# A change to a kernel

A Trainium2 kernel in raw Bass. Each change is traced through the code before it is run; then its result is given, and at the end why.

## The inputs

From the reference program:

~~~python
D_MODEL = 1024
BATCH = 1
SEQ = 512
DEPTH = 1
DEC_BATCH = 8
DEC_SEQ = 8
PAST_LEN = 1024
PAGE_SIZE = 128
HEAD_DIM = 64
ATTN_HEADS = 8
DILATED_GROUPS = ((128, 1), (512, 4), (2048, 16))
N_GROUPS = 3
ATTN_WIDTH = ATTN_HEADS * HEAD_DIM
RWKV_HEADS = 8
RWKV_WIDTH = RWKV_HEADS * HEAD_DIM
DECAY_LORA = 64
ICLR_LORA = 64
GATE_LORA = 128
D_FF = 2816
Q_BLOCK = 128
RMS_EPS = 1e-6
LN_X_EPS = 64e-5
ATTN_COLS = N_GROUPS * 3 * ATTN_WIDTH
SHIFT_SPLITS = (RWKV_WIDTH, 2 * RWKV_WIDTH, 3 * RWKV_WIDTH, 3 * RWKV_WIDTH + DECAY_LORA, 3 * RWKV_WIDTH + DECAY_LORA + ICLR_LORA)
SHIFT_COLS = 3 * RWKV_WIDTH + DECAY_LORA + ICLR_LORA + GATE_LORA
GATE_COLS = 2 * D_MODEL
IN_COLS = ATTN_COLS + SHIFT_COLS + GATE_COLS
kernel_name = 'hybrid_dilated_rwkv7_decoder_step'
~~~

The reference program's inputs, by name, type and shape:

~~~text
x_prompt: float32 [1, 512, 1024]
x_sample: float32 [8, 8, 1024]
cache_kv_w128: float32 [1, 8, 128, 2, 8, 64]
cache_kv_w512: float32 [1, 8, 512, 2, 8, 64]
cache_kv_w2048: float32 [1, 8, 1024, 2, 8, 64]
state_wkv: float32 [1, 8, 8, 64, 64]
state_shift: float32 [1, 8, 1792]
ffn1_norm: float32 [1, 1024]
ffn1_w_gate: float32 [1, 1024, 2816]
ffn1_w_up: float32 [1, 1024, 2816]
ffn1_w_down: float32 [1, 2816, 1024]
mix_norm: float32 [1, 1024]
w_in: float32 [1, 1024, 8448]
attn_q_norm: float32 [1, 3, 64]
attn_k_norm: float32 [1, 3, 64]
rwkv_mu: float32 [1, 1792]
rwkv_w0: float32 [1, 512]
rwkv_w_lora_up: float32 [1, 64, 512]
rwkv_a0: float32 [1, 512]
rwkv_a_lora_up: float32 [1, 64, 512]
rwkv_g_lora_up: float32 [1, 128, 512]
rwkv_k_k: float32 [1, 512]
rwkv_k_a: float32 [1, 512]
rwkv_r_k: float32 [1, 8, 64]
rwkv_ln_gain: float32 [1, 512]
rwkv_ln_bias: float32 [1, 512]
w_branch_attn: float32 [1, 512, 1024]
w_branch_rwkv: float32 [1, 512, 1024]
w_out: float32 [1, 1024, 1024]
ffn2_norm: float32 [1, 1024]
ffn2_w_gate: float32 [1, 1024, 2816]
ffn2_w_up: float32 [1, 1024, 2816]
ffn2_w_down: float32 [1, 2816, 1024]
~~~

## The kernel

This version passes the check below. Parts that the changes do not touch are left out, as marked.

~~~python
from contextlib import ExitStack
import numpy as np
import concourse.bass as bass
from concourse import mybir
F32 = mybir.dt.float32
F32R = mybir.dt.float32r
ALU = mybir.AluOpType
ACT = mybir.ActivationFunctionType
AX = mybir.AxisListType
D, FF = 1024, 2816
SEQ, DB, DS = 512, 8, 8
NS = DB * DS
NT = SEQ + NS
# ... lines 14 to 17 left out
CT = 4
# ... lines 19 to 23 left out
C0 = float(np.exp(-0.5))
# ... lines 25 to 28 left out
KOFF = (0, 320, 832)
NKEY = 1344
W8, W11 = KD * 128, HALF * 128
P_FFN1, P_RW, P_CT, P_ATT, P_MRG, P_OUT, P_FFN2 = 0, 30, 31, 45, 63, 67, 71
N_PAIR = 101
COLS = {}
_n = 0
for _name, _w in (("g1", 8), ("gm", 8), ("g2", 8), ("mu", 14), ("w0", 4), ("a0", 4), ("kk", 4), ("ka", 4), ("rk", 4),
                  ("lng", 4), ("lnb", 4), ("qg", 3), ("kg", 3), ("slp", 8), ("sls", 4), ("eps", 3), ("lnc", 4)):
    COLS[_name] = _n
    _n += _w
NPAR = _n
KCOL = {}
# ... lines 42 to 48 stand in the diff
CFIRST = 3 * 128
XL = KD // 2
PIECE = (15, 18, 16)
N_PIECE = 8 + 28 + 64
QKV_ORDER = ((0, 0), (1, 2), (2, 2), (1, 0), (2, 0), (0, 1), (1, 1), (2, 1), (0, 2))
AHEAD = 5
NORMS = (0, 3, 5, 4, 6, 7)
FILL = {"norm": 9, "tokens": (11, 1, 1, 0), "bonus": 2, "products": 3, "level": (3, 2, 2, 2, 2), "mv": 3, "xk": 2,
        "chunk": (1, 1, 1, 1, 1, 1, 1, 1), "tail": (3, 2)}
RW_UNITS = [("lora", 0, 0), ("lora", 0, 1)] + [("mix", 0, n) for n in range(3)]
for _ct in range(CT):
    RW_UNITS += [("gate", _ct, n) for n in range(3)] + [("mix", _ct + 1, n) for n in range(3) if _ct + 1 < CT] + [("gate", _ct, 3)]
LEVELS = ("m4", "m8", "m16", "m32", "m64")
NMASK = 512 + NKEY
def constants():
    c = np.zeros((128, NCONST), np.float32)
    def put(name, a):
        o, w = KCOL[name]
        c[:a.shape[0], o:o + w] = a
    def both(m):
        return np.concatenate([m[:64, :64], m[64:, 64:]])
    r = np.arange(128)
    t, s = r[:, None], r[None, :]
    put("ident", np.eye(128))
    put("ones", np.ones((128, 128)))
    put("bones", (t // 64 == s // 64))
    for b in (2, 4, 8, 16, 32, 64):
        m = (t // b == s // b) & (t % b >= b // 2) & (s % b < b // 2)
        put("m%d" % b, both(m))
        if b == 2:
            put("m2T", both(m.T))
    put("id2", (t % 64 == s[:, :64]))
    put("SU", both((t // CH == s // CH) & (t < s)))
    put("IU", (t // CH == s // CH) & (t <= s))
# ... lines 83 to 89 stand in the diff
    put("reset", np.broadcast_to(reset, (128, NT)))
    m = np.zeros((128, NMASK), np.float32)
    def negdist(dist, ok):
        return np.where(ok, -dist, NEG)
    res, sub = np.arange(128)[:, None] // 32, np.arange(128)[:, None] % 32
    key = np.arange(32)[None, :]
    for e in range(4):
        for g in (1, 2):
            d = 4 * (32 * e + sub - key)
            o = 256 - 64 * (e + 1) + 32 * (g - 1)
            m[:, o:o + 32] = negdist(d, (d >= 0) & (d % GROUPS[g][1] == 0) & (d <= GROUPS[g][0]))
    key = np.arange(128)[None, :]
    for o, back in ((256, 0), (384, 128)):
        d = back + 4 * sub + res - key
        m[:, o:o + 128] = negdist(d, (d >= 0) & (d <= 128))
    row = np.arange(128)
    b, tt = (row // 16)[:, None], (row % 8)[:, None]
    o = 512
    for g in range(3):
# ... lines 109 to 111 left out
        kb, kt = (np.arange(64) // 8)[None, :], (np.arange(64) % 8)[None, :]
# ... lines 113 to 115 left out
def sample_positions(g):
    p = np.arange(PASTS[g])
    return p if g < 2 else p[p % 16 < DS]
class Own:
    def __init__(self, eng, sem):
        self.eng, self.sem, self.base, self.k = eng, sem, 0, 0
    def __call__(self, ins):
        ins.then_inc(self.sem, 1)
# ... lines 124 to 126 left out
        self.saved, self.per = self.base + self.k, per
# ... lines 128 to 131 left out
class Drained:
    def __init__(self, eng):
        self.eng = eng
    def __call__(self, ins):
        self.eng.drain()
def build(nc, t):
    ctx = ExitStack()
    sems = {}
    def sem(name):
        if name not in sems:
            sems[name] = ctx.enter_context(nc.semaphore(name))
        return sems[name]
    def sb(c, name, shape, dt=F32):
        return c.enter_context(nc.sbuf_tensor(name, shape, dt))
    with ctx:
# ... lines 147 to 152 left out
        ps = ctx.enter_context(nc.psum_tensor("ps", [128, 8, 512], F32))
# ... lines 154 to 157 left out
        def K(name, rows=128):
            o, w = KCOL[name]
            return con[0:rows, o:o + w]
# ... lines 161 to 176 left out
        QKV = sb(ctx, "qkv", [128, 3, 3, NT])
        early = QKV[:, :, :, :].rearrange("p g k n -> p (g k n)")
        with ExitStack() as c:
            LR, LM, ZZ, XX, XT = ([sb(c, "%s%d" % (n, h), [128, 512]) for h in range(2)]
                                  for n in ("lraw", "lmask", "zz", "xx", "xt"))
            PR = [sb(c, "praw%d" % i, [128, NT]) for i in range(2)]
            UR, UK = sb(c, "u_r", [128, NT]), sb(c, "u_k", [128, NT])
            UW, UG = sb(c, "u_wa", [128, NT]), sb(c, "u_g", [128, NT])
            SW, AA, CC, CX = (sb(c, n, [128, NT]) for n in ("sw", "aa", "cum", "cumx"))
            EP, EM, TT = (sb(c, n, [128, NT]) for n in ("exp_p", "exp_m", "tmp"))
            FM = early[:, 0:5 * NT].rearrange("p (a n) -> p a n", a=5)
            KA, BH, KH, RH, UV = (FM[:, i] for i in range(5))
            TOK = sb(c, "tok", [128, 4, 4, 128])
# ... lines 190 to 195 left out
            SV, SVP = sb(c, "sv", [128, CT, 5, NS]), sb(c, "svp", [128, CT, DB])
            SH, SH0 = sb(c, "sh", [128, SHT, 9]), sb(c, "sh0", [128, SHT, DB])
            GL = sb(c, "gl", [128, 512])
        with ExitStack() as c:
# ... lines 200 to 202 left out
            VT, VR = sb(c, "vtok", [128, 4, 128]), sb(c, "vres", [128, 2, 4, 128])
            QP = sb(c, "qperm", [128, SEQ])
            VS = sb(c, "vsam", [64, 3, 128])
            PB = sb(c, "probs", [128, 2, 2, 512])
# ... lines 207 to 209 left out
            SPT = sb(c, "spt", [128, 12, 128])
            MSK, MSC = sb(c, "amask", [128, NMASK]), sb(c, "amask_scaled", [128, 2, 512])
            QB = sb(c, "qblk", [128, 3, DB, 32])
            QA = sb(c, "qall", [128, 3, 128])
            KV = [sb(c, "kv%d" % i, [128, 1152]) for i in range(DB)]
            OS = sb(c, "osam", [128, 256])
            ON = work[:, :, :].rearrange("p a n -> p (a n)")[:, 1792:2304].rearrange("p (n d) -> p n d", n=4)
# ... lines 217 to 222 left out
        SUU = flat(W1)[0:64]
        TOS = [a[0:64, 0:512] for a in (CC, CX, EM, EP)]
        SPREAD = [[a[0:64, 0:512] for a in p] for p in ((UR, UK), (PR[0], PR[1]))]
        SXK, SU0 = XK[:, 0:256], SW[:, 0:256]
        SST = TOK[:, :, :, :].rearrange("p a t n -> p a (t n)")
# ... lines 228 to 234 left out
        def load_unit(sp, P, par_, src, words):
            if not (isinstance(P, int) and P == 0):
                sp.wait_ge(lo_done, 2 * P - 1 + par_)
            sp.dma_start(w_raw[par_][:, 0:words], src).then_inc(loaded[par_], 16)
# ... lines 239 to 252 left out
        def unit_slice(par_, a_hi, a_lo, kw, k, nk, b):
            wk = slice(kw * 128, (kw + 1) * 128)
# ... lines 255 to 271 left out
        def rsqrt_act(own, src, ry, i):
            eps, n = ROOT[i]
            own(nc.scalar.activation(two(ry), src, ACT.Ln, bias=P1("eps", eps), scale=1.0 / n))
            nc.scalar.activation(ry, ry, ACT.Exp, scale=-0.5, bias=P1("lnc", i)).then_inc(sem("rsqrt_guess"), 1)
            own.eng.drain()
        def rsqrt_dve(own, dve, count, src, ry, rt, i):
# ... lines 278 to 280 left out
            nc.vector.scalar_tensor_tensor(two(rt), src, n * (RMS_EPS, KK_EPS, LN_EPS)[eps], two(rt), ALU.add, ALU.mult)\
# ... lines 282 to 291 left out
        NRT = (nrt_first[:, :], nrt[:, :], GI[0][:, 1, :])
        ACC = (None, nrt_first, mA)
        def add_square(dve, m, k):
            dve.wait_ge(sem("sq_ready"), 8 * m + k + 1)
            nc.vector.tensor_tensor(ACC[m][:, :], ACC[m][:, :], SQ[m][k % 2][:, :], ALU.add).then_inc(sem("sq_added"), 1)
            dve.drain()
        def sum_all(pe, m):
            pe.wait_ge(sem("sq_added"), 7 * m)
            for c in range(2):
                last = nc.tensor.matmul(ps[:, 4 + c, 0:HC], K("ones"), ACC[m][:, c * HC:(c + 1) * HC], start=True, stop=True)
            last.then_inc(sem("sq_summed"), 8)
        def square(act, m, k, q):
            out = SQ[m][q]
            if m:
                if k == 0:
                    out = ACC[m]
                elif k >= 3:
                    act.wait_ge(sem("sq_added"), 7 * (m - 1) + k - 2)
            elif k >= 2:
# ... lines 311 to 313 left out
        def sum_squares(pe, m, k, q, start=False, stop=False):
            pe.wait_ge(sem("sq_ready"), 8 * m + k + 1)
            for c in range(2):
                last = nc.tensor.matmul(ps[:, 4 + c, 0:HC], K("ones"), SQ[m][q][:, c * HC:(c + 1) * HC], start=start, stop=stop)
# ... lines 318 to 540 left out
        def rows_of(h):
            return slice(64 * h, 64 * h + 64)
        def tile_of(a, T, h):
            return a[64 * h:64 * h + 64, T * 128:(T + 1) * 128]
        def rwkv_pe(pe):
# ... lines 546 to 551 left out
            def fill(slices):
                nonlocal filled
                for _ in range(slices):
                    i, k = 5 + filled // KD, filled % KD
                    if i == len(RW_UNITS):
                        return
                    P, q = P_RW + i // 2, i % 2
                    if k == 0:
                        unit_wait(pe, P, q)
                    last = unit_slice(q, h_hi, h_lo, k, k, KD, 2 * q)
                    if k == KD - 1:
                        last.then_inc(unit_done, 1)
                    filled += 1
            for cc in range(2):
                for c2 in range(2):
# ... lines 567 to 688 left out
                    for h in range(2):
                        for T in range(4):
                            for e in range(2):
                                last = nc.tensor.matmul(ps[rows_of(e), 7, T * 128 + 64 * h:T * 128 + 64 * h + 64],
                                                        cols(XT[h])(T, e), MV[rows_of(e), T, rows_of(h)], start=True, stop=True)
# ... lines 694 to 696 left out
                    for T in range(4):
                        for e in range(2):
                            tok = slice(64 * e, 64 * e + 64)
# ... lines 700 to 703 left out
                    for e in range(2):
                        rows = rows_of(e)
                        for T in range(4):
                            for h in range(2):
                                o = ps[rows_of(h), IN_BANK[e], 64 * T:64 * T + 64]
                                nc.tensor.matmul(o, TOK[rows, 2, T, rows_of(h)], TOK[rows, 3, T, rows_of(h)], start=(T == 0),
                                                 stop=False, skip_group_check=True)
                                last = nc.tensor.matmul(o, TOK[rows, 1, T, rows_of(h)], W1[rows, T, rows_of(h)], start=False, stop=False,
                                                        skip_group_check=True)
# ... lines 713 to 715 left out
                    for ch in range(1, NCH):
                        e, T = ch % 2, ch // 2
                        pe.wait_ge(sem("st_ready"), 1 + NCH * ct + ch)
                        nc.tensor.matmul(ps[:, IN_BANK[e], 64 * T:64 * T + 64], GG[:, e, T, :], ST[:, ch, :], start=False, stop=True,
                                         skip_group_check=True).then_inc(sem("ds_done"), 1)
                        if ch == 1:
                            for h in range(2):
                                rows = rows_of(h)
                                for k in range(4):
                                    nc.tensor.matmul(ps[rows, 5, k * 128:(k + 1) * 128], TOK[:, 3, k, rows],
                                                     LM[h][:, k * 128:(k + 1) * 128], start=(k == 0), stop=False, skip_group_check=True)
                        for h in range(2):
                            rows = rows_of(h)
                            nc.tensor.matmul(ps[rows, 5, ch * 64:ch * 64 + 64], ST[rows, ch, :], RH[rows, ch * 64:ch * 64 + 64],
                                             start=False, stop=False, skip_group_check=True)
                        if ch in (1, 3):
# ... lines 732 to 734 left out
                            for k in range(4):
                                for h in range(2):
                                    last = nc.tensor.matmul(ps[rows_of(h), 6, 64 * k:64 * k + 64], TOK[rows_of(half), 0, k, rows_of(h)],
                                                            XT[h][rows_of(half), 64 * k:64 * k + 64], start=True, stop=True)
# ... lines 739 to 742 left out
                    for h in range(2):
                        for ch in range(NCH):
                            e, T = ch % 2, ch // 2
                            last = nc.tensor.matmul(ps[64 * e:64 * e + 64, 6 + h, 64 * T:64 * T + 64],
                                                    XK[rows_of(h), 256 * e + 64 * T:256 * e + 64 * T + 64], ST[rows_of(h), ch, :], start=True, stop=True)
                        last.then_inc(sem("u_done"), 1)
                    fill(FILL["tail"][0])
                    for h in range(2):
                        rows = rows_of(h)
                        pe.wait_ge(sem("u_ready"), 2 * ct + h + 1)
                        for T in range(4):
                            last = nc.tensor.matmul(ps[rows, 5, T * 128:(T + 1) * 128], UU[:, T, rows], LR[h][:, T * 128:(T + 1) * 128],
                                                    start=False, stop=True, skip_group_check=True)
# ... lines 756 to 758 left out
        def rwkv_act(act, own):
            def take(kind, ct, n):
# ... lines 761 to 768 left out
                nc.scalar.activation(SH[:, tile, :], PR[e % 2][:, SEQ - 1:NT:DS], ACT.Copy).then_inc(sem("shift_kept"), 1)
# ... lines 770 to 790 left out
            for cc in range(2):
                for c2 in range(2):
# ... lines 793 to 818 left out
                    nc.scalar.activation(SV[:, ct], FM[:, :, SEQ:NT], ACT.Copy)
                    nc.scalar.activation(SVP[:, ct], EP[:, SEQ + DS - 1:NT:DS], ACT.Copy).then_inc(sem("sv_kept"), 1)
# ... lines 821 to 862 left out
        def rwkv_dve(dve, own):
# ... lines 864 to 868 left out
            def mix(kind, ct, n, out):
# ... lines 870 to 875 left out
                s, so = (a[:, SEQ:NT].rearrange("p (b t) -> p b t", t=DS) for a in (p, out))
                V.tensor_tensor(so[:, :, 1:DS], s[:, :, 0:DS - 1], s[:, :, 1:DS], ALU.subtract)
                own(V.tensor_tensor(so[:, :, 0], SH0[:, tile, :], s[:, :, 0], ALU.subtract))
                V.scalar_tensor_tensor(out, out, mu, p[:, :], ALU.mult, ALU.add).then_inc(sem("mixed"), 1)
# ... lines 880 to 887 left out
            for cc in range(2):
                for c2 in range(2):
# ... lines 890 to 894 left out
                    own(V.tensor_tensor_scan(CC[:, :], K("reset"), SW[:, :], 0.0, ALU.mult, ALU.add))
# ... lines 896 to 898 left out
                    own(V.scalar_tensor_tensor(UK[:, :], BH, 1.0, UK[:, :], ALU.add, ALU.mult))
# ... lines 900 to 922 left out
                    def mask(name):
                        return K(name).unsqueeze(1).to_broadcast([128, 4, 64])
                    n_d = [0, 0]
                    def evac_d(h, ins):
                        ins.then_inc(sem("mat_d%d" % h), 1)
# ... lines 928 to 932 left out
                    for h in range(2):
# ... lines 934 to 937 left out
                        V.tensor_tensor(by_tile(XX[h][:, :]), by_tile(XX[h][:, :]), mask("id2"), ALU.add)
                        my(h)
                        V.tensor_tensor(by_tile(XT[h][:, :]), by_tile(XT[h][:, :]), mask("id2"), ALU.add)
# ... lines 941 to 943 left out
                    for lv in range(5):
                        n = 2 + 3 * lv
                        if lv < 4:
# ... lines 947 to 951 left out
                            for h in range(2):
# ... lines 953 to 957 left out
                                evac_d(h, V.tensor_tensor(XX[h][:, 0:256], XX[h][:, 0:256], ps[:, 4 + (2 * n + 2 + h) % 4, 0:256], ALU.add))
                                evac_d(h, V.tensor_tensor(XT[h][:, 0:256], XT[h][:, 0:256], ps[:, 4 + (2 * n + 4 + h) % 4, 0:256], ALU.add))
                        else:
                            for h in range(2):
                                dve.wait_ge(sem("mat_done%d" % h), NPROD * ct + n + 2)
                                my(h)
                                evac_d(h, V.tensor_tensor(XT[h][:, 0:256], XT[h][:, 0:256], ps[:, 4 + (2 * n + 2 + h) % 4, 0:256], ALU.add))
                    for n, out, m in ((NPROD - 3, ZZ, "SU"), (NPROD - 2, LR, "IU"), (NPROD - 1, LM, "IU")):
                        for h in range(2):
# ... lines 967 to 970 left out
                            else:
                                a, b = (v.rearrange("p (t n) -> p t n", t=4) for v in (a, b))
                                evac_d(h, V.tensor_tensor(a, b, K(m).unsqueeze(1).to_broadcast([128, 4, 128]), ALU.mult))
# ... lines 974 to 977 left out
                    for h in range(2):
                        rows = rows_of(h)
                        ins = V.tensor_tensor(GG[rows, :, :, rows], ps[rows, 5:7, :].rearrange("p e (t n) -> p e t n", n=128)[:, :, :, rows],
                                              K("id2")[rows].unsqueeze(1).unsqueeze(1).to_broadcast([64, 2, 4, DH]), ALU.add)
                    ins.then_inc(sem("gg_evac"), 1)
# ... lines 983 to 994 left out
                    for h in range(2):
                        dve.wait_ge(sem("u_done"), 2 * ct + h + 1)
                        V.tensor_tensor(UU[:, :, rows_of(h)], ps[:, 6 + h, 0:256].rearrange("p (t n) -> p t n", n=DH),
                                        W1[:, :, rows_of(h)], ALU.add).then_inc(sem("u_ready"), 1)
# ... lines 999 to 1003 left out
        HEADS = [(ct, h) for ct in range(CT) for h in range(2)]
        def hc(ct, h):
            return slice(128 * ct + 64 * h, 128 * ct + 64 * h + 64)
        def mc(ct, h):
            return slice(256 * h + 64 * ct, 256 * h + 64 * ct + 64)
        def ahead_pe(pe, of, state):
            def fill(slices):
                if of == CT:
                    return
                for _ in range(slices):
                    n, k = state[0] // KD, state[0] % KD
                    P, q = at_unit(of, n)
                    if k == 0:
                        unit_wait(pe, P, q)
                        if of or n:
                            Pb, qb = at_unit(of, n - 1)
                            pe.wait_ge(evac[qb], Pb + 1)
                    last = unit_slice(q, h_hi, h_lo, k, k, KD, FBANK)
                    if k == KD - 1:
                        last.then_inc(unit_done, 1)
                    state[0] += 1
            return fill
        def rwsam_pe(pe, fill):
            def heads(bank, lhs, rhs, where=mc):
                for ct, h in HEADS:
                    last = nc.tensor.matmul(ps[0:64, bank, where(ct, h)], lhs(ct, h), rhs(ct, h), start=True, stop=True)
                last.then_inc(sem("smat"), 1)
            def scores(bank, a, b):
                for ct, h in HEADS:
                    last = nc.tensor.matmul(ps[0:64, bank + h, 64 * ct:64 * ct + 64], SV[rows_of(h), ct, a, :], SV[rows_of(h), ct, b, :],
# ... lines 1034 to 1037 left out
            def tm(a):
                return lambda ct, h: a[:, hc(ct, h)]
            for i, a in enumerate((0, 1, 2, 4)):
                for ct in range(CT):
                    last = nc.tensor.transpose(ps[0:64, 4 + i, 128 * ct:128 * ct + 128], SV[:, ct, a, :], K("ident"))
# ... lines 1043 to 1062 left out
            scores(4, 1, 3)
            pe.wait_ge(sem("s_dve"), 1)
            scores(6, 2, 3)
            fill(2)
            pe.wait_ge(sem("s_dve"), 2)
            heads(2, mm(SMK), tm(TOS[3]), hc)
            pe.wait_ge(sem("s_dve"), 3)
            for ct, h in HEADS:
                last = nc.tensor.matmul(ps[rows_of(h), 5, 64 * ct:64 * ct + 64], TOS[0][:, hc(ct, h)], SXT[:, mc(ct, h)],
                                        start=True, stop=True)
            last.then_inc(sem("smat"), 1)
            fill(2)
            pe.wait_ge(sem("s_act"), 4)
# ... lines 1076 to 1086 stand in the diff
            for ct in range(CT):
                last = nc.tensor.transpose(ps[0:64, 7, 128 * ct:128 * ct + 128], SU0[:, 64 * ct:64 * ct + 64], K("ident"))
            last.then_inc(sem("smat"), 1)
            fill(2)
            pe.wait_ge(sem("s_dve"), 6)
            for h in range(2):
                for ct in range(CT):
# ... lines 1094 to 1113 stand in the diff
            act.wait_ge(unit_done, units_until(P, q))
            if of:
                if n in (1, 2):
                    act.wait_ge(sem("far_v_stored"), 16 * of)
                elif n >= AHEAD:
                    act.wait_ge(sem("kv_stored"), 32 * of)
            nc.scalar.activation(two(QKV[:, g, kind, :]), bank2(bank), ACT.Copy).then_inc(evac[q], 1)
            act.drain()
        def next_hi(act, of, n):
            P, q = at_unit(of, n)
            split_hi(act, P + 1, q, W8)
        def rwsam_act(act, own):
            def take(need, out, src):
                act.wait_ge(sem("smat"), need)
                nc.scalar.activation(out, src, ACT.Copy).then_inc(sem("s_act"), 1)
                act.drain()
            nc.scalar.preload_act_table_set("natural_log_exp_and_others")
            for i in range(2):
                act.wait_ge(sem("s_tr"), i + 1)
                nc.scalar.activation(TOS[i], ps[0:64, 4 + i, :], ACT.Copy).then_inc(sem("s_tok_a"), 1)
# ... lines 1134 to 1147 left out
            nc.scalar.activation(o_rw[:, :, SEQ:NT], ps[:, 4, 0:256].rearrange("p (c n) -> p c n", c=CT), ACT.Copy)\
                .then_inc(sem("o_new"), 1)
            act.drain()
            for ct in range(CT):
# ... lines 1152 to 1155 left out
                act.dma_start(t["wkv_s"][ct], SST[:, ct, :]).then_inc(sem("wkvs_stored"), 16)
        def rwsam_dve(dve, own):
            V = nc.vector
            def by_head(a):
                return a.rearrange("p (h n) -> p h n", h=8)
            def mask(name):
                return K(name, 64)[:, 0:64].unsqueeze(1).to_broadcast([64, 8, 64])
# ... lines 1163 to 1166 left out
            def mask4(name):
                return K(name, 64)[:, 0:64].unsqueeze(1).unsqueeze(1).to_broadcast([64, 2, CT, 64])
            for i in range(2, 4):
                dve.wait_ge(sem("s_tr"), i + 1)
                V.tensor_copy(TOS[i], ps[0:64, 4 + i, :]).then_inc(sem("s_tok_d"), 1)
# ... lines 1172 to 1175 left out
            own(V.tensor_tensor(by_head(SXX), by_head(SLR), mask("m2"), ALU.mult))
            V.tensor_tensor(by_head(SXX), by_head(SXX), mask("ident"), ALU.add)
            V.tensor_tensor(by_head(SXT), by_head(SXT), mask("ident"), ALU.add)
            V.tensor_tensor(by_head(SLM), by_head(SLR), mask("m4"), ALU.mult).then_inc(sem("s_inv"), 1)
# ... lines 1180 to 1182 left out
            V.tensor_tensor(SXX, SXX, ps[0:64, 7, :], ALU.add)
            V.tensor_tensor(SXT, SXT, ps[0:64, 4, :], ALU.add)
            V.tensor_tensor(by_head(SLM), by_head(SLR), mask("m8"), ALU.mult).then_inc(sem("s_inv"), 1)
# ... lines 1186 to 1188 left out
            V.tensor_tensor(SXT, SXT, ps[0:64, 7, :], ALU.add).then_inc(sem("s_dve"), 1)
# ... lines 1190 to 1192 left out
                V.tensor_tensor(by_pair(out), score_banks(2 + 2 * i), mask4(m), ALU.mult).then_inc(sem("s_dve"), 1)
                dve.drain()
            dve.wait_ge(sem("smat"), 12)
            V.tensor_copy(SXK, ps[:, 5, 0:256]).then_inc(sem("s_dve"), 1)
            dve.drain()
            dve.wait_ge(sem("smat"), 15)
            dve.wait_ge(sem("s_act"), 5)
            V.tensor_tensor(SUU, SW1, ps[0:64, 7, :], ALU.add).then_inc(sem("s_dve"), 1)
            dve.drain()
            dve.wait_ge(sem("s_dve"), 6)
            dve.wait_ge(sem("smat"), 16)
            dve.wait_ge(sem("s_tok_d"), 2)
            dve.wait_ge(sem("o_new"), 1)
# ... lines 1206 to 1227 stand in the diff
            dve.drain()
        FO, FS, FY, FT = (EP, UR), (EM, UK), (CX, AA), TT
        def rwout_pe(pe, fill):
            def mean(ct):
                if ct == 0:
                    pe.wait_ge(sem("o_sample"), 1)
                    pe.wait_ge(sem("s_new"), CT)
                else:
                    pe.wait_ge(sem("ln_centred"), ct)
                for c in range(2):
                    last = nc.tensor.matmul(ps[:, 4 + c, 0:HC], K("bones"), o_rw[:, ct, c * HC:(c + 1) * HC], start=True, stop=True)
                last.then_inc(sem("ln_mean"), 1)
            def var(ct):
# ... lines 1241 to 1243 left out
                for c in range(2):
                    last = nc.tensor.matmul(ps[:, 6 + c, 0:HC], K("bones"), FS[ct % 2][:, c * HC:(c + 1) * HC], start=True, stop=True)
# ... lines 1246 to 1283 left out
        def rwout_dve(dve, own):
            V = nc.vector
            def centre(ct):
# ... lines 1287 to 1289 left out
                V.scalar_tensor_tensor(two(FO[ct % 2][:, :]), bank2(4), -1.0 / DH, two(o_rw[:, ct, :]), ALU.mult, ALU.add)\
# ... lines 1291 to 1293 left out
            for ct in range(CT):
# ... lines 1295 to 1298 left out
                own(V.scalar_tensor_tensor(FT[:, :], FT[:, :], P1("lnb", ct), BN[:, ct, :], ALU.add, ALU.add))
# ... lines 1300 to 1305 left out
        SBANK, TBANK, OBANK, FBANK = (4, 5), (6, 7), (2, 3), 0
        SAMPLE_BANK = (7, 2, 3)
        OUT_T, SOUT, SOUT_T = 4, 5, 6
# ... lines 1309 to 1315 left out
        def cols_of(n):
            return slice(first_col(n), 384 if n == 0 else 512)
# ... lines 1318 to 1321 left out
        def att_pe(pe):
            for hp in range(CT):
# ... lines 1324 to 1335 left out
                def norm(i):
# ... lines 1337 to 1342 left out
                    elif i:
                        pe.wait_ge(sem("rsqrt_read"), RS_ATT + 6 * hp + (0, 1, 0, 2, 3, 4)[i])
                    for c in range(2):
                        last = nc.tensor.matmul(ps[:, b + c, 0:HC], K("bones"), asq[i % 2][:, c * HC:(c + 1) * HC], start=True, stop=True)
                    last.then_inc(sem("qk_norm"), 1)
                def turn_residues():
                    pe.wait_ge(sem("v_placed"), 2 * hp + 2)
                    pe.wait_ge(sem("so_evac"), 1 + hp)
                    for pair in range(2):
                        for res in range(4):
                            last = nc.tensor.transpose(ps[:, 6 + pair, 128 * res:128 * res + 128],
                                                       VP[:, res, 128 * pair:128 * pair + 128], K("ident"))
                    last.then_inc(sem("v_tr"), 1)
                def turn_values():
# ... lines 1357 to 1359 left out
                    for T in range(4):
                        nc.tensor.transpose(ps[:, 6, 128 * T:128 * T + 128], QKV[:, 0, 2, 128 * T:128 * T + 128], K("ident"))
                    for j in range(3):
                        last = nc.tensor.transpose(ps[0:64, 7, 128 * j:128 * j + 128], QKV[:, j, 2, SEQ:NT], K("ident"))
# ... lines 1364 to 1379 left out
                if True:
                    def sample_cached(g):
                        k0 = sum(CK[:g])
                        for e in range(2):
                            for i in range(4):
                                o = slice(32 * i, 32 * i + 32)
                                last = nc.tensor.matmul(ps[o, SAMPLE_BANK[g], 0:CK[g]], QB[:, g, 2 * i + e, :],
                                                        KV[4 * e + i][:, k0:k0 + CK[g]], start=(g > 0 and e == 0), stop=(e == 1),
                                                        skip_group_check=True)
# ... lines 1389 to 1391 left out
                    def sample_long():
# ... lines 1393 to 1395 left out
                        for i in range(DB):
# ... lines 1397 to 1399 left out
                    def sample_short():
                        pe.wait_ge(sem("v_evac"), 1 + 2 * hp + 2)
                        for g in range(3):
                            nc.tensor.matmul(ps[:, SAMPLE_BANK[0], 128 + 64 * g:192 + 64 * g], QA[:, g, :], QKV[:, g, 1, SEQ:NT],
                                             start=(g == 0), stop=False, skip_group_check=True)
                        sample_cached(0)
                    def scores(n):
# ... lines 1407 to 1411 left out
                        for back in range(min(n, 1) + 1):
                            k0 = 128 * (n - back)
                            for h in range(2):
                                r, o = rows_of(h), ps[:, SBANK[h], 256 + 128 * back:384 + 128 * back]
                                nc.tensor.matmul(o, QP[r, 128 * n:128 * n + 128], QKV[r, 0, 1, k0:k0 + 128], start=True, stop=True)
                        for g in (1, 2):
                            for res in range(4):
                                for h in range(2):
                                    r = rows_of(h)
# ... lines 1421 to 1425 left out
                    def turn(n):
                        for h in range(2):
# ... lines 1428 to 1432 left out
                            src = [PB[:, n % 2, h, 256 + 128 * back:384 + 128 * back] for back in range(min(n, 1) + 1)]
                            s0 = first_col(n)
                            for pair in range(n // 2 + 1):
                                src.append(PB[:, n % 2, h, s0 + 128 * pair:s0 + 128 * pair + 128])
                            for i, a in enumerate(src):
                                last = nc.tensor.transpose(ps[:, TBANK[h], 128 * i:128 * i + 128], a, K("ident"))
                            last.then_inc(sem("block_turned"), 1)
                    def mix(n):
# ... lines 1441 to 1445 left out
                        for h in range(2):
                            pe.wait_ge(sem("pt_copied%d" % h), 4 * hp + n + 1)
                            dh = slice(64 * h, 64 * h + 64)
                            ob = ps[:, OBANK[n % 2], dh]
                            for back in range(local):
                                nc.tensor.matmul(ob, PT[h][:, back, :], VT[:, n - back, dh], start=(h == 0 and back == 0), stop=False,
                                                 skip_group_check=True)
                            for pair in range(pairs):
                                w = 64 * min(2, n + 1 - 2 * pair)
                                for res in range(4):
                                    r = slice(32 * res, 32 * res + 32)
                                    last = nc.tensor.matmul(ps[r, OBANK[n % 2], dh], PT[h][0:w, local + pair, r],
                                                            VR[0:w, pair, res, dh], start=False, stop=(pair == pairs - 1),
                                                            skip_group_check=True)
# ... lines 1460 to 1465 left out
                    turn(0)
# ... lines 1467 to 1469 left out
                    turn(1)
# ... lines 1471 to 1473 left out
                    turn(2)
                    fill(2)
                    mix(2)
                    turn(3)
                    fill(6)
                    mix(3)
                    def sample_turn(tl):
                        if tl == 2:
                            pe.wait_ge(sem("spt_copied"), 3 * hp + 1)
                        for i in range(4):
                            c, w = STILES[4 * tl + i]
                            last = nc.tensor.transpose(ps[0:w, TBANK[tl % 2], 128 * i:128 * i + 128], SB[:, c:c + w], K("ident"))
# ... lines 1486 to 1493 left out
                    for n in range(4):
                        last = nc.tensor.transpose(ps[:, OUT_T, 128 * n:128 * n + 128], ON[:, n, :], K("ident"))
# ... lines 1496 to 1498 left out
                    for i in range(DB):
                        pe.wait_ge(sem("kv_in%d" % i), 16 * (2 * hp + 2))
                    for half in range(2):
                        def out_of(i):
                            return ps[32 * i:32 * i + 16, SOUT, 128 * half:128 * half + 128]
                        def rows(i):
                            return slice(16 * (4 * half + i), 16 * (4 * half + i) + 16)
# ... lines 1506 to 1519 left out
                    for e in range(2):
                        last = nc.tensor.transpose(ps[:, SOUT_T, 128 * e:128 * e + 128], OS[:, 128 * e:128 * e + 128], K("ident"))
# ... lines 1522 to 1524 left out
        def att_act(act):
            own = Drained(act)
            nc.scalar.preload_act_table_set("natural_log_exp_and_others")
            for hp in range(CT):
# ... lines 1529 to 1582 left out
                def sample_turned(tl):
# ... lines 1584 to 1586 left out
                    ins = nc.scalar.activation(SPT[:, 4 * tl:4 * tl + full, :].rearrange("p k n -> p (k n)"), ps[:, b, 0:128 * full], ACT.Copy)
                    if full == 1:
                        ins = nc.scalar.activation(SPT[0:64, 9:12, :].rearrange("p k n -> p (k n)"), ps[0:64, b, 128:512], ACT.Copy)
                    ins.then_inc(sem("spt_copied"), 1)
# ... lines 1591 to 1615 left out
        def att_dve(dve):
# ... lines 1617 to 1622 left out
            for hp in range(CT):
                if True:
# ... lines 1625 to 1638 left out
                    def v_out(g):
                        dve.wait_ge(sem("v_tr"), 2 * hp + (1 if g == 2 else 2))
                        if g == 2:
                            for pair in range(2):
                                ins = V.tensor_copy(VR[:, pair].rearrange("p r n -> p (r n)"), ps[:, 6 + pair, :])
                        else:
                            V.tensor_copy(VT[:, :, :].rearrange("p t n -> p (t n)"), ps[:, 6, :])
                            ins = V.tensor_copy(VS[:, :, :].rearrange("p g n -> p (g n)"), ps[0:64, 7, 0:384])
                        ins.then_inc(sem("v_evac"), 1)
# ... lines 1648 to 1652 left out
                    def spread():
                        for h in range(2):
                            r = rows_of(h)
                            src = QKV[r, :, 0, SEQ:NT].rearrange("p g (b t) -> p g b t", t=DS)
                            for e in range(2):
                                V.tensor_copy(QB[r, :, e:DB:2, 16 * e + 8 * h:16 * e + 8 * h + 8], src[:, :, e:DB:2, :])
                            ins = V.tensor_copy(QA[r, :, :].rearrange("p g (b n) -> p g b n", n=16)[:, :, :, 8 * h:8 * h + 8], src)
                        ins.then_inc(sem("q_spread"), 1)
# ... lines 1661 to 1677 left out
                    def biased(n):
# ... lines 1679 to 1682 left out
                        for h in range(2):
                            c = cols_of(n)
                            ins = V.tensor_tensor_reduce(PB[:, n % 2, h, c], ps[:, SBANK[h], c], MSC[:, h, c], -1.0, 3.0e38,
                                                         ALU.add, ALU.min, nmx[:, n % 2, h:h + 1])
                        ins.then_inc(sem("block_biased"), 1)
# ... lines 1688 to 1701 left out
                    def scaled(n):
                        dve.wait_ge(sem("block_mixed"), 4 * hp + n + 1)
                        for h in range(2):
                            ins = V.tensor_scalar(ON[:, n, 64 * h:64 * h + 64], ps[:, OBANK[n % 2], 64 * h:64 * h + 64],
                                                  rsum[:, n % 2, h:h + 1], None, ALU.mult)
                        ins.then_inc(sem("block_scaled"), 1)
# ... lines 1708 to 1739 left out
                    for e in range(4):
                        r = slice(32 * e, 32 * e + 16)
                        ins = V.tensor_copy(OS[r, :], ps[r, SOUT, 0:256])
                    ins.then_inc(sem("os_ready"), 1)
                    dve.wait_ge(sem("os_tr"), hp + 1)
                    for h in range(2):
                        r = rows_of(h)
                        ins = V.tensor_copy(o_at[r, hp, SEQ:NT].rearrange("p (b t) -> p b t", t=DS),
                                            ps[r, SOUT_T, 0:256].rearrange("p (b n) -> p b n", n=32)[:, :, 8 * h:8 * h + 8])
                    ins.then_inc(sem("so_evac"), 1)
# ... lines 1750 to 1758 left out
        def merge_act(act):
            for k in range(8):
                src = o_at[:, k, :] if k < 4 else o_rw[:, k - 4, :]
                nc.scalar.activation(o_hi[:, k, :], src, ACT.Copy).then_inc(sem("o_hi_ready"), 1)
# ... lines 1763 to 1775 left out
        def merge_dve(dve, own):
            V = nc.vector
            for k in range(8):
                src = o_at[:, k, :] if k < 4 else o_rw[:, k - 4, :]
                dve.wait_ge(sem("o_hi_ready"), k + 1)
                V.tensor_tensor(o_lo[:, k, :], src, o_hi[:, k, :].bitcast(F32), ALU.subtract).then_inc(sem("o_split"), 1)
                dve.drain()
            with dve.Fori(0, 4) as jj:
                own.enter(jj, 2)
                for q in range(2):
# ... lines 1786 to 1793 left out
                    V.tensor_tensor(mA[:, :], mA[:, :], sR[:, :], ALU.add).then_inc(sem("mrg_ready"), 1)
# ... lines 1795 to 1801 left out
            for k in range(KD):
                q, P = k % 2, P_OUT + k // 2
                dve.wait_ge(unit_done, 2 * P + q + 1)
                V.tensor_tensor(two(x[:, k, :]), two(x[:, k, :]), bank2(2 * q), ALU.add).then_inc(evac[q], 1)
# ... lines 1806 to 1822 left out
        def _(pe):
            begin(pe, "pe")
            pe.drain().then_inc(sem("vc_used"), DB)
# ... lines 1826 to 1899 left out
        def _(sp):
# ... lines 1901 to 1925 left out
            sp.dma_start(SST, t["state"]).then_inc(sem("s_states"), 16)
# ... lines 1927 to 2002 left out
    for kind, ct, n in RW_UNITS:
# ... lines 2004 to 2064 left out
~~~

## The check

Each version is built for the chip and then run in the instruction-level simulator with its race detector on. The run must end, and the outputs must be finite and agree with the reference within bounds. A version can fail by a data race, a semaphore race, a deadlock, NaN or inf, wrong values, a read of memory that it has not written, or a refusal by the build. The simulator fills memory that was never written with NaN and refuses most reads of bytes that still belong to an earlier tile.

## Change 1, to the kernel above

~~~diff
--- before.py
+++ after.py
@@ -42,7 +42,7 @@
 _n = 0
 for _name, _w in (("ident", 128), ("ones", 128), ("bones", 128), ("m2T", 64), ("m2", 64), ("m4", 64), ("m8", 64),
                   ("m16", 64), ("m32", 64), ("m64", 64), ("SU", 64), ("IU", 128), ("SU8", 64), ("IU8", 64),
-                  ("seq", 8), ("id2", 64), ("reset", NT)):
+                  ("seq", 4), ("id2", 64), ("reset", NT)):
     KCOL[_name] = (_n, _w)
     _n += _w
 NCONST = _n
@@ -83,7 +83,7 @@
     t, s = t[:64], s[:, :64]
     put("SU8", (t // DS == s // DS) & (t < s))
     put("IU8", (t // DS == s // DS) & (t <= s))
-    put("seq", (np.arange(64)[:, None] // DS == np.arange(8)[None, :]))
+    put("seq", (np.arange(64)[:, None] % 32 // DS == np.arange(4)[None, :]))
     reset = np.ones(NT)
     reset[0:SEQ:CH] = 0
     reset[SEQ::DS] = 0
@@ -1076,11 +1076,10 @@
             heads(4, mm(SXT), tm(SMV), hc)
             pe.wait_ge(sem("s_dve"), 5)
             pe.wait_ge(sem("s_states"), 16)
-            for ct, h in HEADS:
-                for b in range(DB):
-                    c = slice(64 * ct + 8 * b, 64 * ct + 8 * b + 8)
-                    last = nc.tensor.matmul(ps[rows_of(h), 6, c], SST[rows_of(h), ct, 64 * b:64 * b + 64], SXK[rows_of(h), c],
-                                            start=True, stop=True)
+            for ct, b, h in ((ct, b, h) for ct in range(CT) for b in range(DB) for h in range(2)):
+                c = slice(64 * ct + 8 * b, 64 * ct + 8 * b + 8)
+                last = nc.tensor.matmul(ps[rows_of(h), 6, c], SST[rows_of(h), ct, 64 * b:64 * b + 64], SXK[rows_of(h), c],
+                                        start=True, stop=True)
             last.then_inc(sem("smat"), 1)
             fill(2)
             pe.wait_ge(sem("s_act"), 6)
@@ -1094,20 +1093,25 @@
                     o = ps[rows_of(h), 4, 64 * ct:64 * ct + 64]
                     nc.tensor.matmul(o, SUU[:, hc(ct, h)], SNB[:, mc(ct, h)], start=(ct == 0), stop=False, skip_group_check=True)
                     nc.tensor.matmul(o, TOS[3][:, hc(ct, h)], SNK[:, mc(ct, h)], start=False, stop=True, skip_group_check=True)
-                    for b in range(DB):
-                        c = slice(64 * ct + 8 * b, 64 * ct + 8 * b + 8)
-                        last = nc.tensor.matmul(ps[rows_of(h), 3, c], SST[rows_of(h), ct, 64 * b:64 * b + 64],
-                                                SV[rows_of(h), ct, 3, 8 * b:8 * b + 8], start=True, stop=True)
+            for ct, b, h in ((ct, b, h) for ct in range(CT) for b in range(DB) for h in range(2)):
+                c = slice(64 * ct + 8 * b, 64 * ct + 8 * b + 8)
+                last = nc.tensor.matmul(ps[rows_of(h), 3, c], SST[rows_of(h), ct, 64 * b:64 * b + 64],
+                                        SV[rows_of(h), ct, 3, 8 * b:8 * b + 8], start=True, stop=True)
             last.then_inc(sem("smat"), 1)
-            for ct, h in HEADS:
-                pe.wait_ge(sem("s_spread"), 2 * ct + h + 1)
+            for ct in range(CT):
+                pe.wait_ge(sem("s_spread"), ct + 1)
                 if ct >= 2:
                     pe.wait_ge(sem("s_new"), ct - 1)
-                o = ps[rows_of(h), 5 + ct % 2, :]
-                nc.tensor.matmul(o, TOS[1][:, hc(ct, h)], SPREAD[h][0], start=True, stop=False)
-                nc.tensor.matmul(o, TOS[2][:, hc(ct, h)], SPREAD[h][1], start=False, stop=True).then_inc(sem("s_dstate"), 1)
-                if h:
-                    fill(2)
+                for turn in range(2):
+                    for a in range(2):
+                        for h in range(2):
+                            q = h ^ turn
+                            toks = slice(32 * q, 32 * q + 32)
+                            last = nc.tensor.matmul(ps[rows_of(h), 5 + ct % 2, 256 * q:256 * q + 256], TOS[1 + a][toks, hc(ct, h)],
+                                                    SPREAD[ct % 2][a][toks, 256 * h:256 * h + 256],
+                                                    start=(a == 0), stop=(a == 1), skip_group_check=True)
+                last.then_inc(sem("s_dstate"), 1)
+                fill(2)
         def raw_out(act, of, n, bank):
             P, q = at_unit(of, n)
             g, kind = QKV_ORDER[n]
@@ -1206,22 +1210,23 @@
             V.tensor_tensor(o_rw[:, :, SEQ:NT], o_rw[:, :, SEQ:NT], ps[:, 3, 0:256].rearrange("p (c n) -> p c n", c=CT), ALU.add)\
                 .then_inc(sem("o_sample"), 1)
             dve.drain()
-            seq = K("seq", 64).unsqueeze(2).to_broadcast([64, 8, 64])
+            seq = K("seq", 64).unsqueeze(1).unsqueeze(3).to_broadcast([64, 2, 4, 64])
+            def by_sample(a):
+                return a.rearrange("p (h b n) -> p h b n", h=2, b=4)
             for ct in range(CT):
-                for h in range(2):
-                    if ct:
-                        dve.wait_ge(sem("s_dstate"), 2 * ct + h - 1)
-                    for a, src in ((0, SUU), (1, TOS[3])):
-                        ins = V.tensor_tensor(by_head(SPREAD[h][a]), src[:, hc(ct, h)].unsqueeze(1).to_broadcast([64, 8, 64]),
-                                              seq, ALU.mult)
-                    ins.then_inc(sem("s_spread"), 1)
-                    dve.drain()
+                if ct >= 2:
+                    dve.wait_ge(sem("s_dstate"), ct - 1)
+                for a, src in ((0, SUU), (1, TOS[3])):
+                    both = src[:, 128 * ct:128 * ct + 128].rearrange("p (h n) -> p h n", h=2)
+                    ins = V.tensor_tensor(by_sample(SPREAD[ct % 2][a]), both.unsqueeze(2).to_broadcast([64, 2, 4, 64]), seq, ALU.mult)
+                ins.then_inc(sem("s_spread"), 1)
+                dve.drain()
                 if ct:
                     new_state(dve, own, ct - 1)
             new_state(dve, own, CT - 1)
         def new_state(dve, own, ct):
             V = nc.vector
-            dve.wait_ge(sem("s_dstate"), 2 * ct + 2)
+            dve.wait_ge(sem("s_dstate"), ct + 1)
             own(V.tensor_tensor(SST[:, ct, :], SST[:, ct, :], ps[:, 5 + ct % 2, :], ALU.add))
             s3 = SST[:, ct, :].rearrange("p (b n) -> p b n", b=DB)
             V.tensor_tensor(s3, s3, SVP[:, ct, :].unsqueeze(2).to_broadcast([128, DB, DH]), ALU.mult).then_inc(sem("s_new"), 1)
~~~

### Trace

1. The hunks in order.
 - Hunk 1: constant `seq` narrows from 8 to 4 columns; `id2` and `reset` move down by 4 columns, and NCONST drops by 4.
 - Hunk 2: the `seq` mask becomes `tok % 32 // 8 == b4`.
 - Hunk 3: the bank 6 loop over SST and SXK is reordered to ct, b, h.
 - Hunk 4: the bank 3 loop leaves the bank 4 loop and takes the same order. The state update in banks 5 and 6 becomes eight matmuls per ct over 32-token halves, with `s_spread` and `s_dstate` counted per ct.
 - Hunk 5: DVE fills `SPREAD[ct % 2][a]` for both heads in one instruction, and `new_state` waits for `ct + 1`.

2. Constants. `put` takes o and w from KCOL, and K() slices by the same table. Rows are 64, and the value is [64,4] into a width of 4. Every later name shifts consistently. The float32 offsets stay 4-byte aligned. The load line is left out, but it can only depend on NCONST and CFIRST as far as the printed names show. Nothing is wrong here.

3. DVE operand shapes. `K("seq", 64)` is [64,4]. `unsqueeze(1)` gives [64,1,4], `unsqueeze(3)` gives [64,1,4,1], and the broadcast is [64,2,4,64]. `both` is [64,2,64], then [64,2,1,64], and the broadcast is [64,2,4,64]. The output is [64,512] viewed as [64,2,4,64]. That is three free dims, the rank `mask4` already gives. All tensor inputs are in SBUF: SUU and TOS[3] start at partition 0, as `[0:64]` says, and the constant does too, so no quadrant mismatch arises.

4. Do the values come out right? Take token 43: q = 1, b = 5, b4 = 43 % 32 // 8 = 1. SPREAD holds src[43, 128ct+64h+n] at 256h + 64 + n. The matmul with q = 1 writes bank columns 256 + 64 + n = 320 + n, which is 64·5 + n. `new_state` reads s3 as (b n), so sample 5 gets it. Tokens 0 to 31 do not enter that product. For token 0, q = 0 and b = 0, so it lands in columns 0 to 63. Token 63 gives b4 = 3 and columns 448 to 511. The arithmetic holds.

5. Flags. For h = 0 the order is (q0,a0,start), (q0,a1,stop), (q1,a0,start), (q1,a1,stop). By the Trainium skill's PSUM page, a start clears bits over the whole bank in quadrants 0 and 1, but leaves data. The q0 group is complete in issue order when q1 starts, so its sum survives. h = 1 lives in quadrants 2 and 3, with q1 first and then q0, and the same holds. Each group is two terms in one column range, so accumulation is correct.

6. Semaphores.
 - DVE ct=0: no wait, s_spread 1. PE ct=0 waits 1 and increments s_dstate to 1.
 - DVE ct=1 writes the PR pair, s_spread 2, then new_state(0) waits s_dstate 1 and gives s_new 1.
 - DVE ct=2 rewrites UR and UK after `s_dstate >= 1`, so the ct=0 matmuls have read them.
 - PE ct=2 waits s_spread 3 and s_new 1, so bank 5 has been read by new_state(0).
 - DVE ct=3 waits s_dstate 2 for the PR pair. PE ct=3 waits s_new 2 for bank 6.
 - The final new_state(3) waits 4. PE reaches 4 without needing it.
 There is no cycle. The single increment sits on the last matmul, and matmuls complete in program order.

7. `fill(2)` ran once per ct under `if h:` and runs once per ct now, so the unit count is unchanged. It writes banks FBANK = 0 and 1, away from 5 and 6.

8. Later reuse of SPREAD memory. UR, UK, CX, AA, EP and EM return as FO, FS and FY. `mean(0)` waits `s_new >= CT`, which follows s_dstate 4, so the last reads of the PR pair and UR/UK are behind it. The SXK loop keeps its waits `s_dve 5` and `s_states 16`.

9. Reordered loops. Bank 6 takes h=0 from SBUF rows 0-63 into quadrants 0-1 and h=1 from rows 64-127 into quadrants 2-3. Each bank and quadrant has one row tile only. Bank 3 is the same. Bank 4 uses SUU and TOS[3], both at rows 0-63, for every output. These loops alternate row tiles more often, but never inside one quadrant.

10. Do the eight state matmuls keep that property? The operands are `TOS[1 + a][toks, hc(ct, h)]` with `toks = slice(32 * q, 32 * q + 32)`, so K = 32 and the row tile is q. The output is `ps[rows_of(h), 5 + ct % 2, 256 * q:...]`. At ct=0, bank 5:
 - M1 turn 0 a0: row tile 0 to quadrants 0-1; M2: row tile 32 to quadrants 2-3.
 - M3 turn 0 a1: row tile 0 to 0-1; M4: row tile 32 to 2-3.
 - M5 turn 1 a0: row tile 32 to quadrants 0-1; M6: row tile 0 to quadrants 2-3.
 - M7 and M8 repeat M5 and M6.
 So quadrants 0-1 of bank 5 are written by row tile 0 in M3 and by row tile 32 in M5, with only M4 between. M4 and M6 do the same in quadrants 2-3.

11. Does anything separate M3 and M5? There is no `wait_ge` or drain inside `for turn in range(2)`. The waits stand before the turn loop. Column ranges differ (0-255 against 256-511), but the skill's PSUM page says a collision goes by bank and quadrant, and that two TensorE writes from different row tiles of one tiling mode there raise the error. Pairs inside one turn are kept apart by `rows_of(h)`; the boundary between turns is not.

12. Could M4 hold M5 back? M4 and M5 share row tile 32 but have different column tiles. Column tiles may run at once, so M4 does not surely delay M5, and in-order completion does not keep two streams from overlapping. The old code avoided the case: one K=64 row tile at partition 0 fed both heads here, and in some other places row tiles get separate banks (`IN_BANK[e]`, `6 + h`, `bank + h`). Whether the simulator tracks row tiles is not shown, so this is the uncertain part.

13. Weighing. Values, flags, shapes, counts and buffer reuse all close. What stays open is the turn boundary, met first at ct=0 in bank 5 and repeated for every ct: two row tiles writing one bank and quadrant with nothing ordering them. The forecast is a PSUM bank conflict. A pass is nearly as likely if matmuls on one queue are taken as serial.

Verdict before the run: it fails with a data race (chance of passing: 47 in 100).

### Result

The version failed with a data race.

~~~text
PsumBankConflict: PSUM bank conflict (core 0): PE WRITE(ps) and the earlier PE WRITE(ps) both use PSUM bank 5, partitions 0-31, and nothing orders them: the earlier instruction is PE instruction #6917 and engine PE is only synchronized with PE instructions through #6914. PSUM collision: two Tensor Engine matmuls from different row tiles (stationary operands at SBUF partitions 0 and 32, tiling mode 32x64) write the same PSUM bank quadrant (partitions 0-63 and 0-63) without ordering. The PE array runs different row tiles of one tiling mode concurrently; on trn2 this is NRT error 1004 (PSUM_COLLISION) at 4 or more fp32 columns per matmul and silently wrong sums at 1-2 columns.
Prior Instruction I-4944 :  PE Matmult out=[dt.float32@ps_set+2560:[[4096, 64], [1, 256]]] in=[dt.float32@u_k_set:[[576, 32], [1, 256]], dt.float32@exp_m_set:[[576, 32], [1, 64]]] start_tensor_calc=False stop_tensor_calc=True tile_size=(32, 64) tile_position=(0, 0) 
Current Instruction I-4946 :  PE Matmult out=[dt.float32@ps_set+2816:[[4096, 64], [1, 256]]] in=[dt.float32@u_r_set+18432:[[576, 32], [1, 256]], dt.float32@cumx_set+18432:[[576, 32], [1, 64]]] start_tensor_calc=True stop_tensor_calc=False tile_size=(32, 64) tile_position=(32, 0) 
~~~

## Trying a fix

Steps 10 and 11 found it: I-4944 is M3 (row tile 0) and I-4946 is M5 (row tile 32), both in bank 5, partitions 0-63. A repair must order the two turns; a drain does so and keeps the 32-token halves and every semaphore count.

~~~diff
--- before.py
+++ after.py
@@ -1104,4 +1104,6 @@
                     pe.wait_ge(sem("s_new"), ct - 1)
                 for turn in range(2):
+                    if turn:
+                        pe.drain()
                     for a in range(2):
                         for h in range(2):
~~~

The drain lets M1 to M4 finish before M5 and M6 swap the row tiles, for every ct. The next use of the same bank already waits on `s_new`, so no other turn boundary is open. No semaphore or count is added. What remains is whether the checker takes a PE drain as ordering two matmuls, and whether a left-out line still waits for the old `s_spread` or `s_dstate` counts. Both seem unlikely to fail. Chance of passing: 87 in 100.

The patched version passed the check.

The run confirms that the check takes a PE drain as ordering the turns, and that no hidden count failed; it was not run on a chip. The patch cures the fault and keeps the whole change, giving up the overlap of the two turns at each ct. "must order the two turns" is too strong: separate banks for the two row tiles would also serve. No other printed place shows the same slip.

## Why change 1 failed

The rule is in the message and on the Trainium skill's PSUM page: two TensorE writes from different row tiles of one tiling mode that nothing orders can collide in one bank and 32-partition quadrant, and disjoint columns do not help. Before the change both state matmuls of a head took all 64 token rows from partition 0, so a single row tile wrote each quadrant. On trn2 an overlap of writes this wide would raise error 1004 (PSUM_COLLISION).

The trace in hindsight. The forecast was right, and by the true cause; steps 10 and 11 decided it and hold. The failing run settles step 12's doubt: the simulator does track row tiles, and the order of issue on the one queue does not count as ordering between writes from different row tiles of one tiling mode in one bank and quadrant. It also agrees with step 12 that the intervening M4 does not count as holding M5 back. The recounts of `43 % 32 // 8` = 1, columns 448 to 511, and the `s_spread`, `s_dstate` and `s_new` values hold. Step 2 leaned on a load line that is left out. The patched version keeps the new constants, the SPREAD layout, both groups in one bank and the alternation of banks 5 and 6. Its pass therefore supports, in the simulator, the values of step 4, the accumulation flags of step 5 and the counts and bank reuse of step 6.

To carry over. When matmuls take their contraction rows from different row tiles, as with slices of 32 or 64 partitions, list the row tile against bank and quadrant for every write, boundaries between inner loops included. Different row tiles of one tiling mode need separate banks or quadrants, or a real wait or drain, even where their columns are disjoint.
